# A change to a kernel

A Trainium2 kernel in Tile for eight cores. Each change is traced through the code before it is run; then its result is given, and at the end why.

## The inputs

From the reference program:

~~~python
D_MODEL = 1024
BATCH = 1
SEQ = 1024
DEPTH = 1
D_RNN = D_MODEL
RNN_HEADS = 8
RNN_BLOCK = D_RNN // RNN_HEADS
RNN_CONV = 4
RG_C = 8.0
ATT_HEADS = 8
HEAD_DIM = 128
ATT_WIDTH = ATT_HEADS * HEAD_DIM
Q_BLOCK = 128
D_FF = 3 * D_MODEL
FFN_CONV = 3
EPS = 1e-6
IN_SPLITS = (D_RNN, D_RNN, ATT_WIDTH, ATT_WIDTH, ATT_WIDTH, D_MODEL, D_MODEL)
D_IN = sum(IN_SPLITS)
kernel_name = "hybrid_rglru_stickbreak_adaln_convffn"
_drawn_inputs = setup_float32
def setup_float32(seed: int = 0) -> dict:
    key = jax.random.key(0)
    ks = jax.random.split(key, 24)
    n = jax.random.normal
    L, D = DEPTH, D_MODEL
    u = jax.random.uniform(ks[10], (L, D_RNN), minval=0.9, maxval=0.999)
    a0 = u ** (1.0 / RG_C)
    lam = jnp.log(a0) - jnp.log1p(-a0)
    return {
        "x": n(ks[0], (BATCH, SEQ, D), jnp.float32),
        "c": n(ks[1], (BATCH, D), jnp.float32),
        "ada_w": n(ks[2], (L, D, 6 * D), jnp.float32) * (0.5 * D ** -0.5),
        "ada_b": n(ks[3], (L, 6 * D), jnp.float32) * 0.01,
        "norm1_g": 1.0 + 0.05 * n(ks[4], (L, D), jnp.float32),
        "w_in": n(ks[5], (L, D, D_IN), jnp.float32) * D ** -0.5,
        "conv_w": n(ks[6], (L, RNN_CONV, D_RNN), jnp.float32) * RNN_CONV ** -0.5,
        "conv_b": n(ks[7], (L, D_RNN), jnp.float32) * 0.01,
        "rg_wa": n(ks[8], (L, RNN_HEADS, RNN_BLOCK, RNN_BLOCK), jnp.float32) * RNN_BLOCK ** -0.5,
        "rg_ba": n(ks[9], (L, D_RNN), jnp.float32) * 0.01,
        "rg_wx": n(ks[11], (L, RNN_HEADS, RNN_BLOCK, RNN_BLOCK), jnp.float32) * RNN_BLOCK ** -0.5,
        "rg_bx": n(ks[12], (L, D_RNN), jnp.float32) * 0.01,
        "rg_lambda": lam.astype(jnp.float32),
        "q_norm_g": 1.0 + 0.05 * n(ks[13], (L, HEAD_DIM), jnp.float32),
        "k_norm_g": 1.0 + 0.05 * n(ks[14], (L, HEAD_DIM), jnp.float32),
        "w_out": n(ks[15], (L, D, D), jnp.float32) * D ** -0.5,
        "norm2_g": 1.0 + 0.05 * n(ks[16], (L, D), jnp.float32),
        "ffn_up": n(ks[17], (L, D, 2 * D_FF), jnp.float32) * D ** -0.5,
        "ffn_conv_w": n(ks[18], (L, FFN_CONV, 2 * D_FF), jnp.float32) * FFN_CONV ** -0.5,
        "ffn_conv_b": n(ks[19], (L, 2 * D_FF), jnp.float32) * 0.01,
        "ffn_down": n(ks[20], (L, D_FF, D), jnp.float32) * D_FF ** -0.5,
    }
def setup_float32(seed=0):
    import zlib
    import numpy as np
    out = dict(_drawn_inputs(seed))
    spreads = {}
    factors = {'ada_b': 2.856,
     'conv_b': 5.451,
     'rg_ba': 64.0,
     'rg_bx': 25.317,
     'q_norm_g': 8.0,
     'k_norm_g': 8.0,
     'ffn_conv_b': 8.0}
    for name, (base, spread) in spreads.items():
        noise = np.random.default_rng([zlib.crc32(name.encode()), seed]).standard_normal(out[name].shape)
        drawn = base * np.exp(spread * noise) if base else spread * noise
        out[name] = __import__('jax').numpy.asarray(drawn.astype(out[name].dtype))
    for name, factor in factors.items():
        out[name] = (out[name] * factor).astype(out[name].dtype)
    return out
def setup_inputs():
    return {k: jnp.asarray(v).astype(jnp.bfloat16) for k, v in setup_float32(0).items()}
~~~

## The kernel

This version passes the check below.

~~~python
from concourse import mybir, bass
from concourse.masks import make_identity
G = [list(range(8))]
BF = mybir.dt.bfloat16
F32 = mybir.dt.float32
AF = mybir.ActivationFunctionType
ALU = mybir.AluOpType
AX = mybir.AxisListType
ET = mybir.EngineType
ALLC = ("core_a", "core_b", "hbm")
EPS = 1e-6
SYNC = mybir.DependencyInfo(mybir.DependencyClass.Sync, mybir.DependencyReason.DATA)
def input_shard_spec():
    return {
        "c": (None, ALLC),
        "ada_w": (None, ALLC, None),
        "conv_w": (None, None, ALLC),
        "conv_b": (None, ALLC),
        "rg_wa": (None, ALLC, None, None),
        "rg_ba": (None, ALLC),
        "rg_wx": (None, ALLC, None, None),
        "rg_bx": (None, ALLC),
        "rg_lambda": (None, ALLC),
    }
def kernel(tc, ins, outs):
    nc = tc.nc
    V, S, P, T, SY = nc.vector, nc.scalar, nc.gpsimd, nc.tensor, nc.sync
    def gate(load, after):
        tc.add_manual_dep(load.ins, after.ins.name, SYNC, reason="hold the load back")
    def bcast(pairs, pat, kind, stream):
        dsts = [d for d, _ in pairs]
        with tc.collective(replica_groups=G, shared_outs=dsts, sems=len(pairs), stream=stream) as cc:
            incs = [cc.remote_dma_broadcast_einops(d, s, remote_sem=cc.sems[i], **{kind: pat})
                    for i, (d, s) in enumerate(pairs)]
            for i, d in enumerate(dsts):
                cc.wait_inc(cc.sems[i], incs[i], acquire=[d])
    with tc.sbuf_pool(name="cst", bufs=1) as cst, \
         tc.sbuf_pool(name="wts", bufs=1) as wts, \
         tc.sbuf_pool(name="act", bufs=1) as act, \
         tc.sbuf_pool(name="wk", bufs=2) as wk, \
         tc.psum_pool(name="big", bufs=6) as pbig, \
         tc.psum_pool(name="tp", bufs=2) as ptp:
        def bank(nm, shape=None):
            return pbig.tile(shape or [128, 512], F32, name=nm, tag="b")
        cT = cst.tile([128, 1], BF, name="cT")
        S.dma_start(out=cT[:], in_=ins["c"][0, :].rearrange("(p f) -> p f", f=1))
        aw = wts.tile([128, 6144], BF, name="aw", tag="aw")
        SY.dma_start(out=aw[:, 0:2048], in_=ins["ada_w"][0, :, 0:2048])
        xv = ins["x"][0].rearrange("(t p) f -> p t f", p=128)
        xa = [wts.tile([128, 4, 1024], BF, name="xa%d" % i, tag="wd%d" % i) for i in range(2)]
        for t in range(4):
            SY.dma_start(out=xa[0][:, t, :], in_=xv[:, t, :])
        pid = nc.sync.partition_id()
        erows = cst.tile([64, 128], BF, name="erows")
        S.dma_start(out=erows[0:48, :], in_=ins["ada_b"][0, :].rearrange("(j p) -> j p", p=128))
        S.dma_start(out=erows[48:56, :], in_=ins["norm1_g"][0, :].rearrange("(j p) -> j p", p=128))
        S.dma_start(out=erows[56:64, :], in_=ins["norm2_g"][0, :].rearrange("(j p) -> j p", p=128))
        win = wts.tile([128, 8, 896], BF, name="win", tag="win")
        wi = ins["w_in"][0].rearrange("(k p) f -> p k f", p=128)
        def load_win(s):
            return SY.dma_start(out=win[:, :, s * 128 : (s + 1) * 128], in_=wi[:, :, bass.ds(pid * 128 + s * 1024, 128)])
        for t in range(4):
            SY.dma_start(out=xa[1][:, t, :], in_=xv[:, 4 + t, :])
        load_win(0)
        load_win(2)
        frows = cst.tile([10, 128], BF, name="frows")
        SY.dma_start(out=frows[0:4, :], in_=ins["conv_w"][0])
        for i, n in enumerate(["conv_b", "rg_ba", "rg_bx", "rg_lambda", "q_norm_g", "k_norm_g"]):
            SY.dma_start(out=frows[4 + i : 5 + i, :], in_=ins[n][:])
        rgw = wts.tile([128, 2, 128], BF, name="rgw")
        SY.dma_start(out=rgw[:, 0, :], in_=ins["rg_wa"][0, 0])
        SY.dma_start(out=rgw[:, 1, :], in_=ins["rg_wx"][0, 0])
        for n in (3, 4, 1, 5, 6):
            load_win(n)
        mhalf = cst.tile([128, 8], F32, name="mhalf")
        V.memset(mhalf[:], -0.5)
        onec = cst.tile([128, 1], BF, name="onec")
        V.memset(onec[:], 1.0)
        idf = cst.tile([128, 128], F32, name="idf")
        make_identity(nc, idf[:])
        idb = cst.tile([128, 128], BF, name="idb")
        P.tensor_copy(idb[:], idf[:])
        mneg = cst.tile([128, 128], BF, name="mneg")
        P.memset(mneg[:], 0.0)
        P.affine_select(out=mneg[:], in_=mneg[:], compare_op=ALU.is_gt, fill=1e30, base=0,
                        pattern=[[-1, 128]], channel_multiplier=1)
        ones64 = cst.tile([64, 128], F32, name="ones64")
        V.memset(ones64[:], 1.0)
        modp = cst.tile([128, 48], F32, name="modp")
        modr2 = cst.tile([128, 8, 32], F32, name="modr2")
        mods = cst.tile([128, 48], F32, name="mods")
        modr1 = cst.tile([128, 8, 16], F32, name="modr1")
        A1 = cst.tile([128, 8], F32, name="A1")
        ecol = cst.tile([128, 64], F32, name="ecol")
        pm = ptp.tile([128, 48], F32, name="pm", tag="tp")
        for j in range(16):
            T.matmul(pm[:, j : j + 1], lhsT=aw[:, j * 128 : (j + 1) * 128], rhs=cT[:], start=True, stop=True)
        V.tensor_copy(modp[:, 0:16], pm[:, 0:16])
        bcast([(modr1[:], modp[:, 0:16])], "R p f -> S p R f", "repeat", "m")
        pe_e = ptp.tile([128, 64], BF, name="pe_e", tag="tp")
        T.transpose(pe_e[:], erows[:], idb[0:64, 0:64])
        V.tensor_copy(ecol[:], pe_e[:])
        hT = [[act.tile([128, 4, 512], BF, name="hT%d%d" % (h, i), tag="hT%d%d" % (h, i)) for i in range(2)] for h in range(2)]
        ss = cst.tile([128, 8], F32, name="ss")
        rs = cst.tile([128, 8], F32, name="rs")
        pts = [[pbig.tile([128, 2, 512], BF, name="pts", tag="b") for _ in range(4)], None]
        def norm1_sq(t):
            g = slice(t, t + 1)
            xt = xa[t // 4][:, t % 4, :]
            sq = wk.tile([128, 1024], BF, name="sq", tag="aT")
            if t not in (1, 3):
                S.activation(sq[:], xt, AF.Square, accum_out=ss[:, g])
            else:
                V.scalar_tensor_tensor(sq[:], xt, 1.0, xt, op0=ALU.mult, op1=ALU.mult, accum_out=ss[:, g])
            P.tensor_scalar(rs[:, g], ss[:, g], 1.0 / 1024, EPS, op0=ALU.mult, op1=ALU.add)
            P.tensor_tensor(rs[:, g], rs[:, g], mhalf[:, 0:1], op=ALU.pow)
        def norm1_tr(t):
            h, c0 = t // 4, (t % 4) * 128
            xn = wk.tile([128, 1024], BF, name="xn", tag="at")
            V.tensor_scalar(xn[:], xa[h][:, t % 4, :], rs[:, t : t + 1], None, op0=ALU.mult)
            for k in range(8):
                T.transpose(pts[h][k // 2][:, k % 2, c0 : c0 + 128], xn[:, k * 128 : (k + 1) * 128], idb[:])
        def norm1_fold():
            V.tensor_reduce(mods[:, 0:16], modr1[:].rearrange("p r f -> p f r"), axis=AX.X, op=ALU.add)
            V.tensor_tensor(mods[:, 0:16], mods[:, 0:16], ecol[:, 0:16], op=ALU.add)
            V.scalar_tensor_tensor(A1[:], mods[:, 8:16], 1.0, ecol[:, 48:56], op0=ALU.add, op1=ALU.mult)
        def norm1_out(h):
            for k in range(8):
                o, i_ = hT[h][k // 4][:, k % 4, :], pts[h][k // 2][:, k % 2, :]
                if (k // 2) % 2 == 0:
                    V.tensor_scalar(o, i_, A1[:, k : k + 1], mods[:, k : k + 1], op0=ALU.mult, op1=ALU.add)
                else:
                    S.activation(o, i_, AF.Identity, scale=A1[:, k : k + 1], bias=mods[:, k : k + 1])
        fcol = cst.tile([128, 10], F32, name="fcol")
        cb, lam = fcol[:, 4:5], fcol[:, 7:8]
        dg = cst.tile([128, 4, 128], BF, name="dg")
        sp = cst.tile([128, 1], F32, name="sp")
        spc = cst.tile([128, 2], F32, name="spc")
        hb = cst.tile([128, 2], F32, name="hb")
        gqk = cst.tile([128, 1], F32, name="gqk")
        def small_cols():
            pf = ptp.tile([128, 10], BF, name="pf", tag="tp")
            T.transpose(pf[:], frows[:], idb[0:10, 0:10])
            V.tensor_copy(fcol[:], pf[:])
            for k in range(4):
                V.tensor_scalar(dg[:, k, :], idb[:], fcol[:, k : k + 1], None, op0=ALU.mult)
            S.activation(sp[:], lam, AF.Softplus, scale=-1.0)
            V.tensor_scalar(spc[:, 0:1], sp[:], -4.0, None, op0=ALU.mult)
            V.tensor_scalar(spc[:, 1:2], sp[:], 4.0, None, op0=ALU.mult)
            V.tensor_scalar(hb[:], fcol[:, 5:7], 0.5, None, op0=ALU.mult)
            V.scalar_tensor_tensor(gqk[:], fcol[:, 8:9], -(128.0 ** -0.5), fcol[:, 9:10], op0=ALU.mult, op1=ALU.mult)
        def projT(s, h, nm):
            ps = bank(nm)
            for k in (0, 1, 4, 5, 2, 3, 6, 7):
                T.matmul(ps[:], lhsT=win[:, k, s * 128 : (s + 1) * 128], rhs=hT[h][k // 4][:, k % 4, :],
                         start=(k == 0), stop=(k == 7))
            return ps
        xr = act.tile([128, 1028], BF, name="xr")
        V.memset(xr[:, 0:4], 0.0)
        xc = act.tile([128, 1024], BF, name="xc")
        hs = act.tile([128, 1024], BF, name="hs")
        gy = act.tile([128, 1024], BF, name="gy")
        aas, ths, tis = [None, None], [None, None], [None, None]
        dum = cst.tile([1, 2], F32, name="dum")
        def preload(func):
            S.activation(dum[:, 0:1], onec[0:1, :], func)
        def half(h):
            return slice(h * 512, h * 512 + 512)
        xps, qps = {}, {}
        def xr_mm(h):
            xps[h] = projT(0, h, "p_xr")
        def xr_copy(h):
            V.tensor_copy(xr[:, 4 + h * 512 : 516 + h * 512], xps[h][:])
        def conv(h):
            pc = bank("pc")
            for k in range(4):
                T.matmul(pc[:], lhsT=dg[:, k, :], rhs=xr[:, 1 + k + h * 512 : 513 + k + h * 512], start=(k == 0), stop=(k == 3))
            V.tensor_scalar(xc[:, half(h)], pc[:], cb, None, op0=ALU.add)
        def rgates(h):
            pr = bank("p_r")
            T.matmul(pr[:], lhsT=rgw[:, 0, :], rhs=xc[:, half(h)], start=True, stop=True)
            tr = wk.tile([128, 512], F32, name="tr", tag="tr")
            S.activation(tr[:], pr[:], AF.Tanh, scale=0.5, bias=hb[:, 0:1])
            pi = bank("p_i")
            T.matmul(pi[:], lhsT=rgw[:, 1, :], rhs=xc[:, half(h)], start=True, stop=True)
            ti = wk.tile([128, 512], F32, name="ti", tag="ti")
            aa = wk.tile([128, 512], F32, name="aa", tag="aa")
            S.activation(aa[:], tr[:], AF.Exp, scale=spc[:, 0:1], bias=spc[:, 0:1])
            th = wk.tile([128, 512], F32, name="th", tag="th")
            S.activation(th[:], tr[:], AF.Tanh, scale=spc[:, 1:2], bias=spc[:, 1:2])
            S.activation(ti[:], pi[:], AF.Tanh, scale=0.5, bias=hb[:, 1:2])
            a2 = wk.tile([128, 512], F32, name="a2", tag="a2")
            V.tensor_tensor(a2[:], aa[:], aa[:], op=ALU.mult)
            V.scalar_tensor_tensor(th[:], a2[:], 1.0, th[:], op0=ALU.add, op1=ALU.mult)
            V.scalar_tensor_tensor(ti[:], ti[:], 1.0, xc[:, half(h)], op0=ALU.add, op1=ALU.mult)
            aas[h], ths[h], tis[h] = aa, th, ti
        def rsqrt(h):
            S.activation(ths[h][:], ths[h][:], AF.Sqrt, scale=0.0625)
        def rscan_mul(h):
            V.tensor_tensor(tis[h][:], ths[h][:], tis[h][:], op=ALU.mult)
        def rscan_h(h):
            V.tensor_tensor_scan(hs[:, half(h)], aas[h][:], tis[h][:], 0.0 if h == 0 else hs[:, 511:512], op0=ALU.mult, op1=ALU.add)
        def rscan(h):
            rscan_mul(h)
            rscan_h(h)
        yps = {}
        def yr_part(h):
            ps = projT(1, h, "p_yr")
            yps[h] = ps
        def yr_act(h):
            S.activation(gy[:, half(h)], yps[h][:], AF.Gelu_apprx_tanh)
            V.tensor_tensor(gy[:, half(h)], gy[:, half(h)], hs[:, half(h)], op=ALU.mult)
        qT = act.tile([128, 1024], BF, name="qT")
        kT = act.tile([128, 1024], BF, name="kT")
        kv = act.tile([128, 8, 256], BF, name="kv")
        qms = cst.tile([128, 8], F32, name="qms")
        kss = cst.tile([128, 8], F32, name="kss")
        rk = cst.tile([128, 8], F32, name="rk")
        qsqs, ats, pys = {}, {}, {}
        tga, tgb = [None, None], [None, None]
        mxA = [act.tile([128, 8, 64], BF, name="mxA%d" % h) for h in range(2)]
        def q_mm(h):
            qps[h] = projT(2, h, "p_q")
        def q_act(h):
            qsqs[h] = wk.tile([128, 512], BF, name="qsq", tag="qsq")
            S.activation(qsqs[h][:], qps[h][:], AF.Square)
            V.tensor_copy(qT[:, half(h)], qps[h][:])
        def kv_part(h, g):
            pkv = bank("pkv", [128, 2, 256])
            for b in range(2):
                c0 = (g * 2 + b) * 128
                for k in range(8):
                    T.matmul(pkv[:, b, :], lhsT=hT[h][k // 4][:, k % 4, c0 : c0 + 128], rhs=win[:, k, 384:640],
                             start=(k == 0), stop=(k == 7))
            t0 = h * 4 + 2 * g
            V.tensor_copy(kv[:, t0 : t0 + 2, :], pkv[:])
            for b in range(2):
                k = kv[:, t0 + b, 0:128]
                ksq = wk.tile([128, 128], BF, name="ksq", tag="ksq")
                if g == 0:
                    V.scalar_tensor_tensor(ksq[:], k, 1.0, k, op0=ALU.mult, op1=ALU.mult, accum_out=kss[:, t0 + b : t0 + b + 1])
                else:
                    S.activation(ksq[:], k, AF.Square, accum_out=kss[:, t0 + b : t0 + b + 1])
        def q_norm(h):
            h4 = slice(h * 4, h * 4 + 4)
            pqs = ptp.tile([128, 4], F32, name="pqs", tag="tp")
            for i in range(4):
                T.matmul(pqs[:, i : i + 1], lhsT=qsqs[h][:, i * 128 : (i + 1) * 128], rhs=onec[:], start=True, stop=True)
            V.tensor_scalar(qms[:, h4], pqs[:], 1.0 / 128, EPS, op0=ALU.mult, op1=ALU.add)
            P.tensor_tensor(qms[:, h4], qms[:, h4], mhalf[:, 0:4], op=ALU.pow)
        def k_rms(h):
            h4 = slice(h * 4, h * 4 + 4)
            V.tensor_scalar(kss[:, h4], kss[:, h4], 1.0 / 128, EPS, op0=ALU.mult, op1=ALU.add)
            P.tensor_tensor(rk[:, h4], kss[:, h4], mhalf[:, 0:4], op=ALU.pow)
        def k_norm(h):
            kn = wk.tile([128, 4, 128], BF, name="kn", tag="kn")
            ptk = ptp.tile([128, 4, 128], BF, name="ptk", tag="tp")
            for b in range(4):
                V.tensor_scalar(kn[:, b, :], kv[:, h * 4 + b, 0:128], rk[:, h * 4 + b : h * 4 + b + 1], None, op0=ALU.mult)
                T.transpose(ptk[:, b, :], kn[:, b, :], idb[:])
            V.tensor_scalar(kT[:, half(h)].rearrange("p (b f) -> p b f", b=4), ptk[:], gqk[:], None, op0=ALU.mult)
        pzs, us, pps = {}, {}, {}
        def scores_mm(i):
            n = (i + 1) * 128
            pzs[i] = []
            for h0 in range(0, n, 512):
                h1 = min(h0 + 512, n)
                pz = bank("pz")
                T.matmul(pz[:, 0 : h1 - h0], lhsT=qT[:, i * 128 : (i + 1) * 128], rhs=kT[:, h0:h1], start=True, stop=(h1 != n))
                if h1 == n:
                    T.matmul(pz[:, i * 128 - h0 : n - h0], lhsT=idb[:], rhs=mneg[:], start=False, stop=True)
                pzs[i].append((pz, h0, h1))
        def scores_u(i):
            us[i] = wk.tile([128, 1024], F32, name="u", tag="u")
            for pz, h0, h1 in pzs[i]:
                S.activation(us[i][:, h0:h1], pz[:, 0 : h1 - h0], AF.Sigmoid, scale=qms[:, i : i + 1])
        def scores_p(i):
            n = (i + 1) * 128
            u = us[i]
            pp = wk.tile([128, 1025], F32, name="pp", tag="pp")
            V.memset(pp[:, n : n + 1], 1.0)
            V.tensor_tensor_scan(pp[:, 0:n][:, ::-1], u[:, 0:n][:, ::-1], u[:, 0:n][:, ::-1], 1.0, op0=ALU.mult, op1=ALU.bypass)
            pps[i] = pp
        def scores_d(i):
            n = (i + 1) * 128
            pp = pps[i]
            ats[i] = wk.tile([128, 1024], BF, name="at", tag="at")
            (V if i == 4 else P).tensor_tensor(ats[i][:, 0:n], pp[:, 1 : n + 1], pp[:, 0:n], op=ALU.subtract)
        def scores(i):
            scores_mm(i)
            scores_u(i)
            scores_p(i)
            scores_d(i)
        def values_tr(i):
            pat = ptp.tile([128, 8, 128], BF, name="pat", tag="tp")
            for j in range(i + 1):
                T.transpose(pat[:, j, :], ats[i][:, j * 128 : (j + 1) * 128], idb[:])
            aT = wk.tile([128, 8, 128], BF, name="aT", tag="aT")
            S.copy(aT[:, 0 : i + 1, :], pat[:, 0 : i + 1, :])
            ats[i] = aT
        def values(i):
            h = i // 4
            if i % 4 == 3:
                pys[h] = bank("py")
            c0 = (i % 4) * 128
            for j in range(i + 1):
                T.matmul(pys[h][:, c0 : c0 + 128], lhsT=kv[:, j, 128:256], rhs=ats[i][:, j, :], start=(j == 0), stop=(j == i))
        gps = {}
        def gate_mm(s, h):
            gps[s, h] = projT(s, h, "p_g")
        def gate_a_act(h):
            if (5, h) not in gps:
                gate_mm(5, h)
            tga[h] = wk.tile([128, 512], F32, name="tga", tag="tr")
            S.activation(tga[h][:], gps[5, h][:], AF.Tanh, scale=0.5)
        def gate_a(h):
            if tga[h] is None:
                gate_a_act(h)
            V.scalar_tensor_tensor(gy[:, half(h)], tga[h][:], 1.0, gy[:, half(h)], op0=ALU.add, op1=ALU.mult)
        def gate_b(h):
            if (6, h) not in gps:
                gate_mm(6, h)
            tgb[h] = wk.tile([128, 512], F32, name="tgb", tag="th")
            S.activation(tgb[h][:], gps[6, h][:], AF.Tanh, scale=0.5)
        def mix(h):
            V.scalar_tensor_tensor(tgb[h][:], tgb[h][:], 1.0, pys[h][:], op0=ALU.add, op1=ALU.mult)
            mx = wk.tile([128, 512], BF, name="mx", tag="mx")
            V.scalar_tensor_tensor(mx[:], tgb[h][:], 0.5, gy[:, half(h)], op0=ALU.mult, op1=ALU.add)
            return mx
        SY.dma_start(out=aw[:, 2048:6144], in_=ins["ada_w"][0, :, 2048:6144])
        wo = [wts.tile([128, 4, 1024], BF, name="wo%d" % i, tag="wo%d" % i) for i in range(2)]
        wov = ins["w_out"][0].rearrange("(k p) f -> p k f", p=128)
        for i in range(4):
            SY.dma_start(out=wo[i // 2][:, 2 * (i % 2) : 2 * (i % 2) + 2, :], in_=wov[:, 2 * i : 2 * i + 2, :])
        xrs = act.tile([128, 1024], BF, name="xrs", tag="xt")
        xT = act.tile([128, 8, 128], BF, name="xT")
        for hh in range(2):
            SY.dma_start(out=xrs[hh * 64 : hh * 64 + 64, :], in_=ins["x"][0, bass.ds(pid * 64 + hh * 512, 64), :])
        gr = cst.tile([3, 8, 128], BF, name="gr")
        gcol = cst.tile([128, 8, 3], F32, name="gcol")
        fcw = ins["ffn_conv_w"][0]
        for hf in range(2):
            SY.dma_start(out=gr[:, hf * 3 : hf * 3 + 3, :],
                         in_=fcw[:, bass.ds(pid * 384 + hf * 3072, 384)].rearrange("t (b p) -> b t p", p=128))
            SY.dma_start(out=gr[:, 6 + hf, :],
                         in_=ins["ffn_conv_b"][0, bass.ds(pid * 384 + hf * 3072, 384)].rearrange("(b p) -> b p", p=128))
        wup = wts.tile([128, 8, 768], BF, name="wup")
        wu = ins["ffn_up"][0].rearrange("(k p) f -> p k f", p=128)
        for hf in range(2):
            SY.dma_start(out=wup[:, :, hf * 384 : hf * 384 + 384], in_=wu[:, :, bass.ds(pid * 384 + hf * 3072, 384)])
        def small_tr():
            ptx = ptp.tile([128, 8, 128], BF, name="ptx", tag="tp")
            for k in range(8):
                T.transpose(ptx[:, k, :], xrs[:, k * 128 : (k + 1) * 128], idb[:])
            V.tensor_copy(xT[:], ptx[:])
            pg = ptp.tile([128, 8, 4], BF, name="pg", tag="tp")
            for j in range(8):
                T.transpose(pg[:, j, 0:3], gr[:, j, :], idb[0:3, 0:3])
            V.tensor_copy(gcol[:], pg[:, :, 0:3])
        x1T = act.tile([128, 8, 128], F32, name="x1T")
        x1b = act.tile([128, 8, 128], BF, name="x1b", tag="xt")
        x1k = act.tile([128, 8, 128], BF, name="x1k", tag="xT")
        hA = [act.tile([128, 8, 128], BF, name="hA%d" % b) for b in range(3)]
        A2 = cst.tile([128, 8], F32, name="A2")
        g2d = nc.dram_tensor("g2d", [8, 128], F32)
        halo = act.tile([128, 3, 2, 2], F32, name="halo")
        anchors = {}
        def mod2():
            pm2 = ptp.tile([128, 48], F32, name="pm2", tag="tp")
            for j in range(16, 48):
                T.matmul(pm2[:, j : j + 1], lhsT=aw[:, j * 128 : (j + 1) * 128], rhs=cT[:], start=True, stop=True)
            V.tensor_copy(modp[:, 16:48], pm2[:, 16:48])
            bcast([(modr2[:], modp[:, 16:48])], "R p f -> S p R f", "repeat", "m")
            V.tensor_reduce(mods[:, 16:48], modr2[:].rearrange("p r f -> p f r"), axis=AX.X, op=ALU.add)
            V.tensor_tensor(mods[:, 16:48], mods[:, 16:48], ecol[:, 16:48], op=ALU.add)
            V.scalar_tensor_tensor(A2[:], mods[:, 32:40], 1.0, ecol[:, 56:64], op0=ALU.add, op1=ALU.mult)
        def gate2_row():
            g2b = act.tile([128, 1024], F32, name="g2b", tag="hT10")
            pgt = ptp.tile([8, 128], F32, name="pgt", tag="tp")
            T.transpose(pgt[:], mods[:, 40:48], idf[:])
            g2r = cst.tile([8, 128], F32, name="g2r")
            V.tensor_copy(g2r[:], pgt[:])
            SY.dma_start(out=g2d[:, :], in_=g2r[:])
            SY.dma_start(out=g2b[:], in_=g2d[:, :].rearrange("a b -> (a b)").unsqueeze(0).broadcast_to([128, 1024]))
            return g2b
        def colb(t, j0):
            return t[:, j0 : j0 + 8].unsqueeze(2).broadcast_to([128, 8, 64])
        pmss, r2s, prbs, xas, sq2s = {}, {}, {}, {}, {}
        pos = {}
        def out_mm(h, m0=0, m1=8):
            if m0 == 0:
                pos[h] = bank("po", [128, 8, 64])
            for m in range(m0, m1):
                for k in range(8):
                    T.matmul(pos[h][:, m, :], lhsT=wo[k // 4][:, k % 4, m * 128 : (m + 1) * 128], rhs=mxA[h][:, k, :], start=(k == 0), stop=(k == 7))
        def out_res(h):
            x1 = x1T[:, :, h * 64 : h * 64 + 64]
            t1 = wk.tile([128, 8, 64], F32, name="t1", tag="aa")
            V.tensor_tensor(t1[:], pos[h][:], colb(mods, 16), op=ALU.mult)
            V.tensor_tensor(x1, t1[:], xT[:, :, h * 64 : h * 64 + 64], op=ALU.add)
            sq2s[h] = wk.tile([128, 8, 64], BF, name="sq2", tag="qsq")
            S.activation(sq2s[h][:], x1, AF.Square)
            xas[h] = wk.tile([128, 8, 64], F32, name="xa2", tag="a2")
            V.tensor_tensor(xas[h][:], x1, colb(A2, 0), op=ALU.mult)
            S.copy(x1b[:, :, h * 64 : h * 64 + 64], x1)
        def norm2_ms(h):
            pms = ptp.tile([64, 1], F32, name="pms", tag="tp")
            for m in range(8):
                T.matmul(pms[:], lhsT=sq2s[h][:, m, :], rhs=onec[:], start=(m == 0), stop=(m == 7))
            pmss[h] = pms
        def norm2_rs(h):
            r2 = cst.tile([64, 2], F32, name="r2%d" % h)
            V.tensor_scalar(r2[:, 0:1], pmss[h][:], 1.0 / 1024, EPS, op0=ALU.mult, op1=ALU.add)
            P.tensor_tensor(r2[:, 1:2], r2[:, 0:1], mhalf[0:64, 0:1], op=ALU.pow)
            r2s[h] = r2
        def norm2_bc(h):
            r2 = r2s[h]
            rep = wk.tile([64, 128], F32, name="rep", tag="rep")
            V.tensor_scalar(rep[:], ones64[:], r2[:, 1:2], None, op0=ALU.mult)
            prb = ptp.tile([128, 64], F32, name="prb", tag="tp")
            T.matmul(prb[:], lhsT=rep[:], rhs=idf[0:64, 0:64], start=True, stop=True)
            prbs[h] = prb
        def norm2_out(h):
            prb = prbs[h]
            V.tensor_tensor(xas[h][:], xas[h][:], prb[:].unsqueeze(1).broadcast_to([128, 8, 64]), op=ALU.mult)
            own2 = wk.tile([128, 8, 64], BF, name="own2", tag="mx")
            V.tensor_tensor(own2[:], xas[h][:], colb(mods, 24), op=ALU.add)
            return own2
        ups, tgs, hds = {}, {}, {}
        def up_mm(h, b, hf):
            ps = bank("p_up")
            c0 = hf * 384 + b * 128
            for k in range(8):
                mm = T.matmul(ps[:], lhsT=wup[:, k, c0 : c0 + 128], rhs=h2T[h][k // 4][:, :, k % 4, :], start=(k == 0), stop=(k == 7))
                if k == 0:
                    anchors["up%d%d%d" % (h, b, hf)] = mm
            ups[h, b, hf] = ps
        def up_conv(h, b, hf):
            ps = ups[h, b, hf]
            w = [gcol[:, hf * 3 + t, b : b + 1] for t in range(3)]
            t0 = wk.tile([128, 512], F32, name="t0", tag="ti")
            S.activation(t0[:], ps[:], AF.Identity, scale=w[2], bias=gcol[:, 6 + hf, b : b + 1])
            if h == 0:
                S.copy(halo[:, b, hf, :], ps[:, 510:512])
            V.scalar_tensor_tensor(t0[:, 1:512], ps[:, 0:511], w[1], t0[:, 1:512], op0=ALU.mult, op1=ALU.add)
            if h == 1:
                V.scalar_tensor_tensor(t0[:, 0:1], halo[:, b, hf, 1:2], w[1], t0[:, 0:1], op0=ALU.mult, op1=ALU.add)
                V.scalar_tensor_tensor(t0[:, 0:2], halo[:, b, hf, :], w[0], t0[:, 0:2], op0=ALU.mult, op1=ALU.add)
            V.scalar_tensor_tensor(t0[:, 2:512], ps[:, 0:510], w[0], t0[:, 2:512], op0=ALU.mult, op1=ALU.add)
            return t0
        def up_g(h, b):
            tgs[h, b] = up_conv(h, b, 0)
        def up_v(h, b):
            v0 = up_conv(h, b, 1)
            gg = wk.tile([128, 512], BF, name="gg", tag="gg")
            S.activation(gg[:], tgs[h, b][:], AF.Gelu_apprx_tanh)
            hds[h, b] = wk.tile([128, 512], BF, name="hd", tag="hd", bufs=3)
            V.tensor_tensor(hds[h, b][:], gg[:], v0[:], op=ALU.mult)
        def send_f(h, b):
            send_a2a(hA[b][:, :, h * 64 : h * 64 + 64], hds[h, b])
        def send(dst, src, pat, kind):
            sem = free_sems.pop()
            inc = cc.remote_dma_broadcast_einops(dst, src, remote_sem=sem, **{kind: pat})
            cc.wait_inc(sem, inc, acquire=[dst])
        def send_a2a(dst, src):
            send(dst, src[:].rearrange("p (s f) -> p s f", s=8), "R p S f -> S p R f", "rearrange")
        def send_h2(h, own2):
            for i in range(2):
                send(h2T[h][i][:], own2[:, 4 * i : 4 * i + 4, :], "R p k f -> S p R k f", "repeat")
        def x1_rows():
            ptr = ptp.tile([128, 8, 128], BF, name="ptr", tag="tp")
            for m in range(8):
                T.transpose(ptr[:, m, :], x1b[:, m, :], idb[:])
            V.tensor_copy(x1k[:], ptr[:])
        def ffn_down():
            pds = [bank("pd%d" % q) for q in range(2)]
            for b, q in ((0, 0), (1, 0), (0, 1), (2, 0), (1, 1), (2, 1)):
                for r in range(8):
                    j = 3 * r + b
                    T.matmul(pds[q][:], lhsT=hA[b][:, r, :], rhs=wd[j // 4][:, j % 4, q * 512 : q * 512 + 512],
                             start=(b == 0 and r == 0), stop=(b == 2 and r == 7))
            for q in range(2):
                o32 = wk.tile([128, 512], F32, name="o32", tag="aa")
                V.tensor_tensor(o32[:], pds[q][:], g2b[:, q * 512 : q * 512 + 512], op=ALU.mult)
                ob = wk.tile([128, 512], BF, name="ob", tag="kn")
                V.tensor_tensor(ob[:], o32[:], x1k[:, 4 * q : 4 * q + 4, :].rearrange("p a b -> p (a b)"), op=ALU.add)
                oA = wts.tile([128, 8, 512], BF, name="oA%d" % q, tag="wo%d" % q)
                bcast([(oA[:], ob[:])], "R p f -> S p R f", "repeat", "o")
                for h in range(2):
                    SY.dma_start(out=outs[0][0, h * 512 : h * 512 + 512, q * 512 : q * 512 + 512].rearrange("(r p) f -> p r f", p=64),
                                 in_=oA[h * 64 : h * 64 + 64, :, :])
        with tc.manual_schedule(engines={ET.PE, ET.Activation, ET.DVE, ET.Pool}):
            norm1_sq(0)
            norm1_sq(1)
            norm1_tr(0)
            norm1_sq(3)
            norm1_sq(2)
            norm1_tr(1)
            norm1_tr(2)
            norm1_tr(3)
            norm1_sq(4)
            norm1_sq(5)
            norm1_sq(6)
            norm1_fold()
            norm1_out(0)
            norm1_sq(7)
            xr_mm(0)
            pts[1] = [pbig.tile([128, 2, 512], BF, name="pts", tag="b") for _ in range(4)]
            norm1_tr(4)
            norm1_tr(5)
            xr_copy(0)
            norm1_tr(6)
            small_cols()
            q_mm(0)
            norm1_tr(7)
            q_act(0)
            conv(0)
            norm1_out(1)
            rgates(0)
        with tc.manual_schedule(engines={ET.PE, ET.Activation}):
            kv_part(0, 0)
            q_norm(0)
            kv_part(0, 1)
            k_rms(0)
            yr_part(0)
            rsqrt(0)
            xr_mm(1)
            xr_copy(1)
            k_norm(0)
            rscan(0)
            yr_act(0)
            preload(AF.Sigmoid)
            conv(1)
            for i in (3, 2, 1, 0):
                scores(i)
            mod2()
            gate_a(0)
            values_tr(3)
            gate_b(0)
        h2T = [[act.tile([128, 8, 4, 64], BF, name="h2T%d%d" % (h, i), tag=("h2T0%d" if h == 0 else "hT0%d") % i) for i in range(2)]
               for h in range(2)]
        land = [mxA[0], mxA[1], h2T[0][0], h2T[0][1], h2T[1][0], h2T[1][1]] + hA
        with tc.collective(replica_groups=G, shared_outs=[t[:] for t in land], sems=12, stream="w") as cc:
            free_sems = list(cc.sems)
            with tc.manual_schedule(engines={ET.PE, ET.Activation}):
                values_tr(2)
                values(3)
                values_tr(1)
                values(2)
                values_tr(0)
                values(1)
                rgates(1)
                values(0)
                send_a2a(mxA[0][:], mix(0))
                q_mm(1)
                q_act(1)
                small_tr()
                rsqrt(1)
                kv_part(1, 0)
                q_norm(1)
            wd = [wts.tile([128, 4, 1024], BF, name="wd%d" % j, tag=("wd0", "wd1", "wd2", "wd3", "aw", "win")[j]) for j in range(6)]
            wdv = ins["ffn_down"][0].rearrange("(k p) f -> p k f", p=128)
            after = ["up000", "up000", "up001", "up010", "up011", "up020", "up021", "up100", "up100", "up101", "up101", "up110"]
            def load_wd(lo, hi):
                for n in range(lo, hi):
                    j, i = n // 2, n % 2
                    gate(SY.dma_start(out=wd[j][:, 2 * i : 2 * i + 2, :], in_=wdv[:, j * 4 + 2 * i : j * 4 + 2 * i + 2, :]), anchors[after[n]])
            with tc.manual_schedule(engines={ET.PE, ET.Activation, ET.DVE, ET.Pool}):
                kv_part(1, 1)
                k_rms(1)
                preload(AF.Sigmoid)
                gate_mm(5, 1)
                rscan_mul(1)
                out_mm(0, 0, 4)
                k_norm(1)
                out_mm(0, 4, 8)
                gate_a_act(1)
                scores_mm(7)
                scores_u(7)
                out_res(0)
                scores_mm(6)
                gate_mm(6, 1)
                norm2_ms(0)
                scores_p(7)
                norm2_rs(0)
                scores_d(7)
                scores_u(6)
                rscan_h(1)
                gate_b(1)
                scores_mm(5)
                norm2_bc(0)
                scores_p(6)
                scores_u(5)
                scores_mm(4)
                own2 = norm2_out(0)
                send_h2(0, own2)
                scores_d(6)
                scores_p(5)
                scores_d(5)
                scores_u(4)
                scores_p(4)
                scores_d(4)
                values_tr(7)
                preload(AF.Gelu_apprx_tanh)
                yr_part(1)
                values(7)
                yr_act(1)
                gate_a(1)
                values_tr(6)
                values(6)
                values_tr(5)
                values_tr(4)
                values(5)
                values(4)
                mx1 = mix(1)
                send_a2a(mxA[1][:], mx1)
            with tc.manual_schedule(engines={ET.PE, ET.Activation}):
                up_mm(0, 0, 0)
                up_mm(0, 0, 1)
                up_g(0, 0)
                up_v(0, 0)
                load_wd(0, 3)
                out_mm(1)
                out_res(1)
                up_mm(0, 1, 0)
                norm2_ms(1)
                norm2_rs(1)
                up_mm(0, 1, 1)
                up_g(0, 1)
                norm2_bc(1)
                send_h2(1, norm2_out(1))
                send_f(0, 0)
                up_v(0, 1)
                send_f(0, 1)
                up_mm(0, 2, 0)
                up_mm(0, 2, 1)
                up_g(0, 2)
                up_v(0, 2)
                send_f(0, 2)
                x1_rows()
                g2b = gate2_row()
                load_wd(3, 7)
                for b in range(3):
                    up_mm(1, b, 0)
                    up_g(1, b)
                    up_mm(1, b, 1)
                    up_v(1, b)
                    send_f(1, b)
            load_wd(7, 12)
        ffn_down()
~~~

## The check

Each version is built for the chip and then run in the instruction-level simulator with its race detector on. The run must end, and the outputs must be finite and agree with the reference within bounds. A version can fail by a data race, a semaphore race, a deadlock, NaN or inf, wrong values, a read of memory that it has not written, or a refusal by the build. The simulator fills memory that was never written with NaN and refuses most reads of bytes that still belong to an earlier tile. Tile gives a tile its slot at its first write; tiles of one tag take their slots in the order in which the code first writes them, while other ready work may be reordered; a deadlock over slots is found when the kernel is built. The race detector takes semaphore waits and drains, with what follows from them, as order. Queue order serves between TensorE's matmuls and transposes, except in the row-tile case below; on another engine it does not order a compute instruction's write after an earlier compute instruction's read, whatever the distance. It also counts as data races, when nothing orders them, two engines on one PSUM bank and 32-partition quadrant, reads included; two matmuls from different row tiles of one tiling mode into one bank and quadrant; and two Pool instructions in which different Q7 cores both read or both write the same 16 partitions, the cores being counted from each operand's start partition. A wait on an engine's compute instruction covers its earlier compute instructions. Most reads of SBUF or PSUM bytes last written under another tensor's name are refused, padding included.

## Change 1, to the kernel above

~~~diff
--- before.py
+++ after.py
@@ -1,5 +1,7 @@
 from concourse import mybir, bass
+from concourse.libnrt import CoreAddress, get_dma_mask_from_physical
 from concourse.masks import make_identity
+from concourse.replica_groups import logical_to_physical_core_id
 G = [list(range(8))]
 BF = mybir.dt.bfloat16
 F32 = mybir.dt.float32
@@ -474,6 +476,7 @@
             V.tensor_copy(x1k[:], ptr[:])
         def ffn_down():
             pds = [bank("pd%d" % q) for q in range(2)]
+            obs, oAs = [], []
             for b, q in ((0, 0), (1, 0), (0, 1), (2, 0), (1, 1), (2, 1)):
                 for r in range(8):
                     j = 3 * r + b
@@ -484,11 +487,25 @@
                 V.tensor_tensor(o32[:], pds[q][:], g2b[:, q * 512 : q * 512 + 512], op=ALU.mult)
                 ob = wk.tile([128, 512], BF, name="ob", tag="kn")
                 V.tensor_tensor(ob[:], o32[:], x1k[:, 4 * q : 4 * q + 4, :].rearrange("p a b -> p (a b)"), op=ALU.add)
-                oA = wts.tile([128, 8, 512], BF, name="oA%d" % q, tag="wo%d" % q)
-                bcast([(oA[:], ob[:])], "R p f -> S p R f", "repeat", "o")
+                obs.append(ob)
+                oAs.append(wts.tile([128, 8, 512], BF, name="oA%d" % q, tag="wo%d" % q))
+            with tc.collective(replica_groups=G, shared_outs=[t[:] for t in oAs], sems=2, stream="o") as cc:
+                for arm in tc.SwitchCoreId([ET.Pool], n=128):
+                    rank = arm.logical % 8
+                    first = arm.logical - rank
+                    phys = logical_to_physical_core_id(first)
+                    to = CoreAddress.from_physical(phys)
+                    for q in range(2):
+                        cc.remote_dma(oAs[q][:, rank, :], obs[q][:], remote_sem=cc.sems[q], pid=to.pnc, routing_id=to.rid,
+                                      dma_engine_mask=get_dma_mask_from_physical(arm.pa.phys, phys))
+                    if rank == 0:
+                        total = sum(get_dma_mask_from_physical(logical_to_physical_core_id(first + r), phys).bit_count() for r in range(8))
+                        for q in range(2):
+                            cc.wait_inc(cc.sems[q], total, acquire=[oAs[q][:]])
+            for q in range(2):
                 for h in range(2):
                     SY.dma_start(out=outs[0][0, h * 512 : h * 512 + 512, q * 512 : q * 512 + 512].rearrange("(r p) f -> p r f", p=64),
-                                 in_=oA[h * 64 : h * 64 + 64, :, :])
+                                 in_=oAs[q][h * 64 : h * 64 + 64, :, :])
         with tc.manual_schedule(engines={ET.PE, ET.Activation, ET.DVE, ET.Pool}):
             norm1_sq(0)
             norm1_sq(1)
~~~

### Trace

1. Hunks in order.
   - Imports: `CoreAddress`, `get_dma_mask_from_physical` and `logical_to_physical_core_id` are added; no memory is touched.
   - Head of `ffn_down`: two Python lists, `obs` and `oAs`.
   - Loop over q: `oA%d` is still taken from `wts` with tag `wo%d`, shape [128, 8, 512] BF. Its `bcast` goes away, and the tiles are only collected.
   - New collective on stream "o": two semaphores, `SwitchCoreId` on Pool with n=128, two `remote_dma` per arm into `oAs[q][:, rank, :]`, and a `wait_inc` per q under `if rank == 0`.
   - Stores to `outs[0]`: moved after the collective, reading `oAs[q]`, four on every core.

2. Sizes and slots. `wo0` is 4·1024·2 = 8192 bytes per partition and `oA0` is 8·512·2 = 8192 bytes, in the same slot; likewise `wo1` and `oA1`. The matmul operands `wo[...]` are last read in `out_mm(1)`, well before `ffn_down`. Space does not grow. Is the second tile in flight a problem for `ob`? Tag `kn` has two slots from `bufs=2`; the last `kn` before is from `k_norm(1)`. `ob0` and `ob1` take one each, and both stay live until the remote DMAs have read them. `o32` takes the two `aa` slots. No third tile of either tag follows, so no cycle over slots arises here.

3. Destinations of the remote DMAs. For arm 0: rank = 0, first = 0, `phys` is the physical id of core 0, and the target is `oAs[q][:, 0, :]` on core 0. For arm 3: rank = 3, first = 3 − 3 = 0, same `phys`, target `oAs[q][:, 3, :]` on core 0. For arm 7: rank = 7, first = 0, target `oAs[q][:, 7, :]`, again on core 0. A higher arm, such as 11, gives rank = 3 and first = 8, the first core of another group of eight. So `to` is always the first core of the group. Source [128, 512] and destination [128, 512] agree, both BF in SBUF. The eight writers fill disjoint 1024-byte columns, so core 0's `oA0` and `oA1` are complete after 8 writes each.

4. Semaphore counts. Does core 0 wait for all? `total` is the sum, over r = 0..7, of the bit count of the mask from core `first + r` to `phys`, and each sender uses the mask `get_dma_mask_from_physical(arm.pa.phys, phys)`. The summed masks name the same pairs provided that `arm.pa.phys` is the arm's physical id. The Trainium skill's DMA page says each participating engine posts its own increment after its data, which fits a count by mask bits. `sems[0]` serves q = 0 and `sems[1]` q = 1, so one half cannot fill the other's count. On core 0 the wait acquires `oAs[q][:]`, and the stores there follow it.

5. Reuse on the receiving side. Can a sender write core 0's `oA0` while core 0 still reads `wo0`? The tiles are in `shared_outs` of the collective, as they were in the removed `bcast`. How the collective passes readiness for a destination that only one core uses lies in the builder and is not printed; the old use of `shared_outs` rested on the same mechanism for every core. No fault is shown by the printed lines.

6. The waits that left with the removed block. The old `bcast` ran `remote_dma_broadcast_einops` with "R p f -> S p R f", where S ranges over receivers. Every core therefore received all eight R columns and executed `cc.wait_inc(..., acquire=[d])`. The new wait sits under `if rank == 0`. On cores 1 to 7 there is no wait and, by step 3, no arriving data either. Do those cores still read `oAs`?

7. The stores carry no condition. `for q in range(2): for h in range(2): SY.dma_start(out=outs[0][...], in_=oAs[q][h * 64 : h * 64 + 64, :, :])` stands outside the switch, so all eight cores issue it. Core 3, q = 0, h = 0: it reads partitions 0–63, 8·512 elements of `oA0`. Who wrote those bytes on core 3, under that name? `remote_dma` in arm 3 writes core 0's copy only. No memset, local copy or other arm touches core 3's `oA0`. The last writer of that slot on core 3 is the load `SY.dma_start(out=wo[i // 2]..., in_=wov...)`, under the name `wo0`. For q = 1 it is `wo1`. The bytes thus still belong to an earlier tile, which the check refuses to let a DMA read.

8. Could a local write be implied? Listing the tiles in `shared_outs` declares them as destinations; it moves no data. Even if the declaration moved the bytes to the new name on core 3, they would be unwritten there, and the store would read memory never written. Either form is the same class of failure. Were the ownership rule not applied, core 3 would store w_out weights as its output rows.

9. Remaining places. Matmuls for q = 0 and q = 1 go to separate banks `pd0` and `pd1`; their order is unchanged. `rank` matches the row order `(r p)` of the store and the token rows loaded with `pid * 64 + hh * 512`, given the same core numbering. Pool issues SBUF-only DMAs, so no PSUM rule applies to it.

10. Weighing. On core 0 the count and columns close. On cores 1 to 7 the unconditional stores read `oA0` and `oA1` with no writer, on every schedule, because the only destination is the group's first core. That is certain from the printed lines, unless those cores' reads are outside what is checked. The forecast is a refused read of bytes belonging to `wo0` or `wo1`; wrong output or a builder refusal over the one-sided wait are less likely.

Verdict before the run: it reads memory that it has not written, or goes out of bounds (chance of passing: 14 in 100).

### Result

The version read memory that it had not written, or went out of bounds.

~~~text
concourse.bass_interp.WorkerFailure: Worker process crashed during simulation: 2 (exit code 1), 3 (exit code 1), 4 (exit code 1), 5 (exit code 1), 6 (exit code 1), 7 (exit code 1)
Worker 2 raised RuntimeError: Attempt to read data for sbuf tensor oA0_1473 (id: 192) accessed memory that's potentially conflicting with
- wo0_232 (line 333, id: 51)
(The other workers' errors are in this exception's `raised`, and on stderr.)
~~~

## Trying a fix

Steps 6 and 7 found this fault. The message names `oA0` against `wo0` on worker 2, and lists workers 2 to 7. The stores must stand where `rank == 0` guards the wait, keeping the one-core gather.

~~~diff
--- before.py
+++ after.py
@@ -503,8 +503,7 @@
                         for q in range(2):
                             cc.wait_inc(cc.sems[q], total, acquire=[oAs[q][:]])
-            for q in range(2):
-                for h in range(2):
-                    SY.dma_start(out=outs[0][0, h * 512 : h * 512 + 512, q * 512 : q * 512 + 512].rearrange("(r p) f -> p r f", p=64),
-                                 in_=oAs[q][h * 64 : h * 64 + 64, :, :])
+                            for h in range(2):
+                                P.dma_start(out=outs[0][0, h * 512 : h * 512 + 512, q * 512 : q * 512 + 512].rearrange("(r p) f -> p r f", p=64),
+                                            in_=oAs[q][h * 64 : h * 64 + 64, :, :])
         with tc.manual_schedule(engines={ET.PE, ET.Activation, ET.DVE, ET.Pool}):
             norm1_sq(0)
~~~

Only the group's first core now reads `oA0` and `oA1`, after its announced count; cores 1 to 7 read neither. The stores move to the Pool queue because the switch names only that engine. Core 0 issues its own sends first, so the wait does not block them. The main risk is the check comparing `outs[0]` on every core, since seven copies then stay unwritten. A wrong mask count could also surface. Passing is somewhat likelier than not. Chance of passing: 62 in 100.

The patched version passed the check.

The pass confirms that no core reads an unfilled `oA` tile and that the check accepts `outs[0]` stored by the group's first core alone; the patched version was not run on a chip. The patch cures the fault and keeps the gather. It gives up the rows on cores 1 to 7, and moves the four stores from the SP queue to Pool, a move that no run tested alone. The printed lines show no other place to mend.

## Why change 1 failed

The checker's rule decides the case: most reads of SBUF or PSUM bytes last written under another tensor's name are refused, these DMA reads among them. Before the change the broadcast filled `oA0` and `oA1` on every core, so stores issued by all eight cores each had a writer on their own core. The change sends only to the group's first core but leaves the stores on all eight, so on the others the slot still holds `wo0` or `wo1`.

The name check is the simulator's: by the code alone, cores 1 to 7 would store `w_out` weights as their output (not run).

The trace in hindsight. The forecast was right. Step 7 decided it, and step 3 supplied the ground. Step 5 left the receivers' readiness to the builder, unprinted; the patched version keeps those sends, so its pass shows no fault there in the simulator. Step 8 left two forms open, bytes still under the earlier name or bytes moved and unwritten; the message shows the first on worker 2, whose error is the only one printed. Step 6 says that every core executed the old `cc.wait_inc` and that cores 1 to 7 now have no wait. Both are wrong: `cc.wait_inc` by default only declares a count, for which later accesses of the acquired buffers wait, and a store after the join waits on every core for the largest count over the arms, because the join pads the other arms up to it. That padding supplies no data, so the step's point about missing data stands.

To carry over. When a broadcast to all cores becomes sends to one core, check every later read of the destination tile that still runs on all cores: each needs a writer on that same core, under that name.
